# A change to a kernel

A Trainium2 kernel in Tile for eight cores. Each change is traced through the code before it is run; then its result is given, and at the end why.

## The inputs

From the reference program:

~~~python
D_MODEL = 2048
BATCH = 1
SEQ = 512
DEPTH = 1
D_MIX = D_MODEL
NSA_WIDTH = D_MIX // 2
NSA_HEAD_DIM = 64
NSA_HEADS = NSA_WIDTH // NSA_HEAD_DIM
NSA_KV_HEADS = 4
NSA_GROUP = NSA_HEADS // NSA_KV_HEADS
NSA_KV_WIDTH = NSA_KV_HEADS * NSA_HEAD_DIM
CMP_BLOCK = 32
CMP_STRIDE = 16
CMP_HIDDEN = 4 * NSA_HEAD_DIM
SEL_BLOCK = 64
SEL_TOP = 8
SEL_BONUS = 1.0e4
WINDOW = 512
Q_BLOCK = 128
HGRN_WIDTH = D_MIX - NSA_WIDTH
HGRN_HEAD_DIM = 128
HGRN_HEADS = HGRN_WIDTH // HGRN_HEAD_DIM
HGRN_CHUNK = 64
EPS = 1e-6
NEG_INF = -1e30
IN_SPLITS = [NSA_WIDTH] + [NSA_KV_WIDTH] * 6 + [3 * NSA_HEADS, NSA_WIDTH] + [HGRN_WIDTH] * 4
D_IN = sum(IN_SPLITS)
kernel_name = "hymba_nsa_hgrn2_layer"
_drawn_inputs = setup_float32
def setup_float32(seed: int = 0) -> dict:
    key = jax.random.key(0)
    ks = jax.random.split(key, 16)
    nrm = lambda k, shape, s: jax.random.normal(k, shape, dtype=jnp.float32) * s
    gain = lambda k, shape: 1.0 + nrm(k, shape, 0.02)
    return {
        "x": nrm(ks[0], (BATCH, SEQ, D_MODEL), 1.0),
        "norm_in": gain(ks[1], (DEPTH, D_MODEL)),
        "w_in": nrm(ks[2], (DEPTH, D_MODEL, D_IN), D_MODEL ** -0.5),
        "cmp_pe_k": nrm(ks[3], (DEPTH, CMP_BLOCK, NSA_HEAD_DIM), 0.1),
        "cmp_w1_k": nrm(ks[4], (DEPTH, CMP_BLOCK * NSA_HEAD_DIM, CMP_HIDDEN), (CMP_BLOCK * NSA_HEAD_DIM) ** -0.5),
        "cmp_w2_k": nrm(ks[5], (DEPTH, CMP_HIDDEN, NSA_HEAD_DIM), CMP_HIDDEN ** -0.5),
        "cmp_pe_v": nrm(ks[6], (DEPTH, CMP_BLOCK, NSA_HEAD_DIM), 0.1),
        "cmp_w1_v": nrm(ks[7], (DEPTH, CMP_BLOCK * NSA_HEAD_DIM, CMP_HIDDEN), (CMP_BLOCK * NSA_HEAD_DIM) ** -0.5),
        "cmp_w2_v": nrm(ks[8], (DEPTH, CMP_HIDDEN, NSA_HEAD_DIM), CMP_HIDDEN ** -0.5),
        "lower_bounds": nrm(ks[9], (DEPTH + 1, HGRN_WIDTH), 0.1),
        "nsa_out_norm": gain(ks[10], (DEPTH, NSA_WIDTH)),
        "hgrn_out_norm": gain(ks[11], (DEPTH, HGRN_WIDTH)),
        "w_out": nrm(ks[12], (DEPTH, D_MIX, D_MODEL), D_MIX ** -0.5),
        "final_norm": gain(ks[13], (D_MODEL,)),
    }
def setup_float32(seed=0):
    import zlib
    import numpy as np
    out = dict(_drawn_inputs(seed))
    spreads = {}
    factors = {'norm_in': 2.769,
     'cmp_pe_k': 8.0,
     'nsa_out_norm': 32.608,
     'hgrn_out_norm': 31.459,
     'final_norm': 7.692,
     'cmp_pe_v': 4.57}
    for name, (base, spread) in spreads.items():
        noise = np.random.default_rng([zlib.crc32(name.encode()), seed]).standard_normal(out[name].shape)
        drawn = base * np.exp(spread * noise) if base else spread * noise
        out[name] = __import__('jax').numpy.asarray(drawn.astype(out[name].dtype))
    for name, factor in factors.items():
        out[name] = (out[name] * factor).astype(out[name].dtype)
    return out
def setup_inputs():
    return {k: jnp.asarray(v).astype(jnp.bfloat16) for k, v in setup_float32(0).items()}
~~~

## The kernel

This version passes the check below. Parts that the changes do not touch are left out, as marked.

~~~python
import numpy as np
import ml_dtypes
import concourse.bass as bass
from concourse import mybir
BF = mybir.dt.bfloat16
F32 = mybir.dt.float32
ACT = mybir.ActivationFunctionType
ALU = mybir.AluOpType
AX = mybir.AxisListType
S = 512
D = 2048
NT = 4
NK = 16
NEG = -1e30
EPS = 1e-6
def input_shard_spec():
    return {}
def _consts():
    p = np.arange(128)[:, None]
    f = np.arange(128)[None, :]
    ident = (p == f).astype(np.float32)
    m1 = np.where(f > p, NEG, 0.0)
# ... lines 23 to 34 left out
    for l in range(7):
        L = 1 << l
# ... lines 37 to 57 left out
def _slopes():
    s = (2.0 ** (-8.0 * np.arange(1, 17) / 16)).astype(np.float32)
    hi = s.astype(ml_dtypes.bfloat16)
    lo = (s - hi.astype(np.float32)).astype(ml_dtypes.bfloat16)
    out = np.zeros((8, NT, 2, 32), ml_dtypes.bfloat16)
    for c in range(8):
        for h in range(2):
            out[c, :, h, 0] = hi[2 * c + h]
            out[c, :, h, 1] = lo[2 * c + h]
    return out.reshape(8, NT * 64)
def kernel(tc, ins, outs):
    nc = tc.nc
    pid = nc.sync.partition_id()
    grp = pid // 2
    apid = nc.scalar.partition_id()
    sp = nc.sync
    aq = nc.scalar
    w_in = ins["w_in"][0]
    GRP = [list(range(8))]
    idn, cpk = _consts()
# ... lines 78 to 81 left out
    with tc.sbuf_pool(name="sb", bufs=1) as sb, tc.sbuf_pool(name="wk", bufs=3) as wk, \
            tc.psum_pool(name="ps", bufs=1) as ps:
        NB = {"mm": 3, "st": 2, "ob": 2, "pm": 1}
        def bank(tag="mm", dt=F32):
            return ps.tile([128, 512 if dt == F32 else 1024], dt, name=tag, tag=tag, bufs=NB[tag])
        mhalf = sb.tile([128, 8], F32, name="mhalf")
        nc.gpsimd.memset(mhalf[:], -0.5)
        def rpow(dst, src):
            nc.gpsimd.tensor_tensor(dst, src, mhalf[:, 0:src.shape[1]], op=ALU.pow)
        identt = sb.tile([128, 128], BF, name="identt")
        ident = identt[:]
        sp.dma_start(out=ident, in_=idram[:, :])
        rows = sb.tile([128, 128], BF, name="rows")
        nc.vector.memset(rows[:], 0.0)
        grow = sb.tile([128, 128], BF, name="grow")
        nc.vector.memset(grow[:], 0.0)
        sp.dma_start(out=grow[0:16, :], in_=ins["norm_in"][0].rearrange("(k p) -> k p", p=128))
        aq.dma_start(out=rows[32:48, :], in_=ins["cmp_pe_k"][0].rearrange("(j h) d -> j (h d)", h=2))
        aq.dma_start(out=rows[64:80, :], in_=ins["cmp_pe_v"][0].rearrange("(j h) d -> j (h d)", h=2))
        aq.dma_start(out=rows[96:98, :], in_=ins["lower_bounds"][:, bass.ds(apid * 128, 128)])
        aq.dma_start(out=rows[98:99, :], in_=ins["nsa_out_norm"][:, bass.ds(apid * 128, 128)])
        aq.dma_start(out=rows[99:100, :], in_=ins["hgrn_out_norm"][:, bass.ds(apid * 128, 128)])
        xtt = sb.tile([128, NT * 8 * 258], BF, name="xtt", tag="xt")
        xt = xtt[:, 0:NT * D].rearrange("p (i d) -> p i d", i=NT)
        x2 = ins["x"][0].rearrange("(i p) d -> p i d", p=128)
        def wload(tile, c0, off, n):
            sp.dma_start(out=tile[:, :, c0:c0 + n],
                         in_=w_in[:, bass.ds(off, n)].rearrange("(k p) c -> p k c", p=128))
        wT1 = sb.tile([128, NK, 128], BF, name="wT1")
        wT2 = sb.tile([128, NK, 128], BF, name="wT2")
        wT3 = sb.tile([128, NK, 128], BF, name="wT3")
        wT4 = sb.tile([128, NK, 128], BF, name="wT4")
        wT5 = sb.tile([128, NK, 128], BF, name="wT5")
        wN1 = sb.tile([128, NK, 262], BF, name="wN1")
        wN2 = sb.tile([128, NK, 256], BF, name="wN2")
        for i in range(2):
            sp.dma_start(out=xt[:, i, :], in_=x2[:, i, :])
        wload(wT5, 0, pid * 128 + 4656, 128)
        for i in range(2, NT):
            sp.dma_start(out=xt[:, i, :], in_=x2[:, i, :])
        wload(wT2, 0, grp * 64 + 1536, 64)
        wload(wT2, 64, grp * 64 + 2048, 64)
        wload(wT3, 0, pid * 128, 128)
        maug = sb.tile([128, NT, 64], BF, name="maug")
        sp.dma_start(out=maug[:].rearrange("p i c -> p (i c)"), in_=sdram[bass.ds(pid, 1), :].to_broadcast([128, NT * 64]))
        maug4 = maug[:].rearrange("p i (h c) -> p i h c", h=2)
        kaug = [sb.tile([128, 512], BF, name=f"kaug{b}") for b in range(2)]
        kcaug = sb.tile([128, 128], BF, name="kcaug")
        nc.gpsimd.memset(kcaug[0:64, :], 0.0)
        sp.dma_start(out=kaug[0][64:72, :], in_=adram[:, 0:512])
        sp.dma_start(out=kaug[1][64:72, :], in_=adram[:, 512:1024])
        sp.dma_start(out=kcaug[64:72, :], in_=adram[:, 1024:1152])
        cp = sb.tile([128, 128 * 2 + 128 + 512 + 1024], BF, name="cp")
        sp.dma_start(out=cp[:, 0:896], in_=cdram[:, 0:896])
        wload(wT4, 0, pid * 128 + 3632, 128)
        wload(wT1, 0, grp * 64 + 1024, 64)
        wload(wT1, 64, grp * 64 + 1280, 64)
        m1 = cp[:, 0:128]
        m2 = cp[:, 128:256]
        mc1 = cp[:, 256:384].rearrange("p (i n) -> p i n", i=NT)
        mc2 = cp[:, 384:896]
        hm = cp[:, 896:1920].rearrange("p (l t) -> p l t", l=8)
        wload(wN1, 0, grp * 64 + 1792, 64)
        wload(wN1, 64, grp * 64 + 2304, 64)
        wload(wN1, 128, pid * 6 + 2560, 6)
        wload(wN1, 134, pid * 128 + 2608, 128)
        sp.dma_start(out=cp[:, 896:1920], in_=cdram[:, 896:1920])
        w1 = sb.tile([128, 2, NK, 256], BF, name="w1", tag="w1")
        sp.dma_start(out=w1[:, 0], in_=ins["cmp_w1_k"][0].rearrange("(k p) c -> p k c", p=128))
        sp.dma_start(out=w1[:, 1], in_=ins["cmp_w1_v"][0].rearrange("(k p) c -> p k c", p=128))
        w2 = sb.tile([128, 2, 128], BF, name="w2")
        sp.dma_start(out=w2[:, :, 0:64], in_=ins["cmp_w2_k"][0].rearrange("(k p) c -> p k c", p=128))
        sp.dma_start(out=w2[:, :, 64:128], in_=ins["cmp_w2_v"][0].rearrange("(k p) c -> p k c", p=128))
        wload(wN2, 0, pid * 128 + 5680, 128)
        wload(wN2, 128, pid * 128 + 6704, 128)
        wo = sb.tile([128, NK, 256], BF, name="wo")
        wod = ins["w_out"][0].rearrange("(a r p) c -> p r a c", a=2, p=128)
        wo4 = wo[:].rearrange("p (r a) c -> p r a c", a=2)
        for a in range(2):
            sp.dma_start(out=wo4[:, :, a, :], in_=wod[:, :, a, bass.ds(pid * 256, 256)])
        xres = sb.tile([128, NT, 256], BF, name="xres")
        sp.dma_start(out=xres[:], in_=x2[:, :, bass.ds(pid * 256, 256)])
        fbc = sb.tile([128, 256], BF, name="fbc")
        sp.dma_start(out=fbc[:], in_=ins["final_norm"][None, bass.ds(pid * 256, 256)].to_broadcast([128, 256]))
        pg = bank("ob", BF)
        nc.tensor.transpose(pg[:, 0:128], grow[:], ident)
        gcol = sb.tile([128, 16, 1], F32, name="gcol")
        nc.vector.tensor_copy(gcol[:, :, 0], pg[:, 0:16])
        pr = bank("pm", BF)
        nc.tensor.transpose(pr[:, 0:128], rows[:], ident)
        cols = sb.tile([128, 128], BF, name="cols")
        nc.vector.tensor_copy(cols[:], pr[:, 0:128])
        dl = sb.tile([128, 1], F32, name="dl")
        nc.vector.tensor_tensor(dl[:], cols[:, 96:97], cols[:, 97:98], op=ALU.subtract)
        ogn = sb.tile([128, 2], F32, name="ogn")
        nc.vector.tensor_copy(ogn[:], cols[:, 98:100])
        thl = sb.tile([128, 1], F32, name="thl")
        nc.scalar.activation(thl[:], dl[:], ACT.Tanh, scale=0.5)
        fB = sb.tile([128, 1], F32, name="fB")
        fA = sb.tile([128, 1], F32, name="fA")
        fnB = sb.tile([128, 1], F32, name="fnB")
        nc.vector.tensor_scalar(fB[:], thl[:], -0.25, 0.25, op0=ALU.mult, op1=ALU.add)
        nc.vector.tensor_scalar(fA[:], fB[:], -1.0, 1.0, op0=ALU.mult, op1=ALU.add)
        nc.vector.tensor_scalar(fnB[:], fB[:], -1.0, None, op0=ALU.mult)
        hT = sb.tile([128, NK, S], BF, name="hT", tag="hT")
        bf_ = bank()
        ss2 = sb.tile([128, NT, 2], F32, name="ss2")
        def transpose_x(i):
            ti = slice(i * 128, (i + 1) * 128)
            for g in range(2):
                pt = bank("st" if g else "mm", BF)
                for k in range(8):
                    kk = 8 * g + k
                    nc.tensor.transpose(pt[:, k * 128:(k + 1) * 128], xt[:, i, kk * 128:(kk + 1) * 128], ident)
                nd = 4 if g else 8
                nc.vector.tensor_tensor(hT[:, 8 * g:8 * g + nd, ti], pt[:, 0:nd * 128].rearrange("p (k t) -> p k t", t=128),
                                        gcol[:, 8 * g:8 * g + nd, :].to_broadcast([128, nd, 128]), op=ALU.mult)
                for k in range(nd, 8):
                    nc.scalar.activation(hT[:, 8 * g + k, ti], pt[:, k * 128:(k + 1) * 128], ACT.Copy,
                                         scale=gcol[:, 8 * g + k, :])
        def squares(i):
            for g in range(2):
                jk = wk.tile([128, 1024], BF, name="junk", tag="junk" if i < 3 else "junkv", bufs=2 if i < 3 else 1)
                xs = xt[:, i, g * 1024:(g + 1) * 1024]
                if i < 3:
                    nc.scalar.activation(jk[:], xs, ACT.Square, accum_out=ss2[:, i, g:g + 1])
                else:
                    nc.vector.scalar_tensor_tensor(jk[:], xs, 1.0, xs, op0=ALU.mult, op1=ALU.mult,
                                                   accum_out=ss2[:, i, g:g + 1])
        def first(i):
            ti = slice(i * 128, (i + 1) * 128)
            for k in range(NK):
                nc.tensor.matmul(bf_[:, ti], lhsT=wT5[:, k, :], rhs=hT[:, k, ti], start=(k == 0), stop=(k == NK - 1))
        ss = sb.tile([128, NT], F32, name="ss")
        rstd = sb.tile([128, NT], F32, name="rstd")
        nrA = sb.tile([128, NT, 3], F32, name="nrA")
        hrstd = sb.tile([128, NT], F32, name="hrstd")
        rh = sb.tile([128, 2, NT], BF, name="rh")
        rbc = sb.tile([128, S], F32, name="rbc")
        def statistics():
            nc.vector.tensor_tensor(ss[:], ss2[:, :, 0], ss2[:, :, 1], op=ALU.add)
            nc.vector.tensor_scalar(rstd[:], ss[:], 1.0 / D, EPS, op0=ALU.mult, op1=ALU.add)
            for q, w in enumerate((4.0 / 64, 4.0 / 128, 4.0 * EPS)):
                nc.vector.tensor_scalar(nrA[:, :, q], rstd[:], w, None, op0=ALU.mult)
            yield
            rpow(rstd[:], rstd[:])
            yield
            nc.vector.tensor_scalar(hrstd[:], rstd[:], 0.5, None, op0=ALU.mult)
            nc.vector.tensor_copy(rh[:, 0, :], rstd[:])
            nc.vector.tensor_tensor(rh[:, 1, :], rstd[:], rh[:, 0, :], op=ALU.subtract)
            yield
        def broadcast_rstd():
            rb = bank("pm")
            for i in range(NT):
                for q in range(2):
                    nc.tensor.matmul(rb[:, i * 128:(i + 1) * 128], lhsT=rh[:, q, i:i + 1].to_broadcast([128, 128]),
                                     rhs=ident, start=(q == 0), stop=(q == 1))
            yield
            nc.vector.tensor_copy(rbc[:], rb[:])
            yield
        def projT(w, evac):
            b = bank()
            for k in range(NK):
                nc.tensor.matmul(b[:], lhsT=w[:, k, :], rhs=hT[:, k, :], start=(k == 0), stop=(k == NK - 1))
                if k % 4 == 3:
                    yield
            yield from evac(b)
        Ks, Qs = [], []
        for l in range(9):
            kb = sb.tile([128, S], BF, name=f"kb{l}")
            qb = sb.tile([128, S], BF, name=f"qb{l}")
            if 0 < l < 7:
                nc.gpsimd.memset(kb[:], 0.0)
            if l < 7:
                nc.gpsimd.memset(qb[:], 0.0)
            Ks.append(kb)
            Qs.append(qb)
        fz = sb.tile([128, S], F32, name="fz")
        th = sb.tile([128, S], F32, name="th")
        ff = sb.tile([128, S], F32, name="ff")
        KS = sb.tile([128, S], F32, name="KS")
        qh = sb.tile([128, S], F32, name="qh")
        QP = sb.tile([128, S], F32, name="QP")
        qhb = sb.tile([128, S], BF, name="qhb")
        def evac_f():
            nc.vector.tensor_tensor(fz[:], bf_[:], rbc[:], op=ALU.mult)
            yield
            nc.scalar.activation(th[:], fz[:], ACT.Tanh, scale=0.5)
            yield
            nc.vector.tensor_scalar(ff[:], th[:], fB[:], fA[:], op0=ALU.mult, op1=ALU.add)
            yield
        def evac_ks():
            nc.gpsimd.tensor_scalar(KS[:], th[:], fnB[:], fB[:], op0=ALU.mult, op1=ALU.add)
            yield
        def evac_q(b):
            nc.vector.tensor_tensor(qh[:], b[:], rbc[:], op=ALU.mult)
            yield
            nc.vector.tensor_tensor(QP[:], qh[:], ff[:], op=ALU.mult)
            yield
        def evac_qhb():
            nc.scalar.activation(qhb[:], qh[:], ACT.Copy)
            yield
        def evac_k(b):
            for a in range(2):
                nc.vector.tensor_tensor(kaug[a][0:64, :], b[64 * a:64 * a + 64, :], rbc[64 * a:64 * a + 64, :], op=ALU.mult)
            yield
        qaug = [sb.tile([128, S], BF, name=f"qaug{h}") for h in range(2)]
        def evac_qa(b):
            for h in range(2):
                nc.vector.scalar_tensor_tensor(qaug[h][0:64, :], b[64 * h:64 * h + 64, :], 0.125,
                                               rbc[64 * h:64 * h + 64, :], op0=ALU.mult, op1=ALU.mult)
            yield
        def augrows(nr, i0, i1):
            pm = bank("pm", BF)
            for i in range(i0, i1):
                nc.tensor.transpose(pm[0:64, i * 128:(i + 1) * 128], maug[:, i, :], ident)
            yield
            for h in range(2):
                nc.vector.tensor_copy(qaug[h][64:64 + nr, i0 * 128:i1 * 128], pm[32 * h:32 * h + nr, i0 * 128:i1 * 128])
            yield
        kcB = [sb.tile([128, 264], BF, name=f"kcB{b}") for b in range(2)]
        kcA = [sb.tile([128, 256], BF, name=f"kcA{b}") for b in range(2)]
        for a in range(2):
            nc.gpsimd.tensor_copy(kcA[a][:, 248:256], cols[:, 32 + 32 * a:40 + 32 * a])
            nc.gpsimd.tensor_copy(kcB[a][:, 256:264], cols[:, 40 + 32 * a:48 + 32 * a])
        def evac_c(b):
            for a in range(2):
                src = b[64 * a:64 * a + 64, :].rearrange("p (s e) -> p e s", e=2)
                r = rbc[64 * a:64 * a + 64, :].rearrange("p (s e) -> p e s", e=2)
                for e in range(2):
                    nc.vector.tensor_tensor(kcB[a][64 * e:64 * e + 64, 0:256], src[:, e, :], r[:, e, :], op=ALU.mult)
                nc.vector.tensor_copy(kcA[a][:, 0:248], kcB[a][:, 0:248])
            yield
        Tl = [ff]
        def halves(l):
            L = 1 << l
            return [t[:].rearrange("p (b h t) -> p b h t", h=2, t=L) for t in (QP, KS, Qs[l], Ks[l])]
        def double_q(l):
            q3, _, qd, _ = halves(l)
            nc.scalar.activation(qd[:, :, 1, :], q3[:, :, 1, :], ACT.Copy)
            yield
            if l < 8:
                nb = S // (2 << l)
                t3 = Tl[l][:, 0:2 * nb].rearrange("p (b h) -> p b h", h=2)
                nc.vector.tensor_tensor(q3[:, :, 1, :], q3[:, :, 1, :], t3[:, :, 0:1].to_broadcast([128, nb, 1 << l]), op=ALU.mult)
                T2 = sb.tile([128, nb], F32, name=f"T{l}")
                nc.vector.tensor_tensor(T2[:], t3[:, :, 0], t3[:, :, 1], op=ALU.mult)
                Tl.append(T2)
                yield
        def double_k(l):
            _, k3, _, kd = halves(l)
            if l == 0:
                nc.scalar.activation(Ks[0][:], KS[:], ACT.Copy)
            else:
                nc.scalar.activation(kd[:, :, 0, :], k3[:, :, 0, :], ACT.Copy)
            yield
            if l < 8:
                nb = S // (2 << l)
                t3 = Tl[l][:, 0:2 * nb].rearrange("p (b h) -> p b h", h=2)
                nc.gpsimd.tensor_tensor(k3[:, :, 0, :], k3[:, :, 0, :], t3[:, :, 1:2].to_broadcast([128, nb, 1 << l]), op=ALU.mult)
                yield
        nm = sb.tile([128, NT, 2, 3], F32, name="nm")
        def rowmax(i, h, a):
            ti = slice(i * 128, (i + 1) * 128)
            n = (i + 1) * 128
            lg = bank("st")
            nc.tensor.matmul(lg[:, 0:n], lhsT=qaug[h][0:66, ti], rhs=kaug[a][0:66, 0:n], start=True, stop=False)
            nc.tensor.matmul(lg[:, i * 128:n], lhsT=ident, rhs=m1, start=False, stop=True)
            yield
            nc.vector.tensor_reduce(nm[:, i, h, a:a + 1], lg[:, 0:n], axis=AX.X, op=ALU.max)
            yield
        A7, A8, AM = {}, {}, {}
        def cross7(c):
            bk = bank("st")
            nc.tensor.matmul(bk[:, 0:128], lhsT=Ks[7][:, (c - 1) * 128:c * 128], rhs=Qs[7][:, c * 128:(c + 1) * 128], start=True, stop=True)
            A7[c] = sb.tile([128, 128], BF, name=f"a7{c}")
            yield
            nc.scalar.activation(A7[c][:], bk[:, 0:128], ACT.Copy)
            yield
        def cross8(s):
            bk = bank("st")
            nc.tensor.matmul(bk[:, 0:256], lhsT=Ks[8][:, s * 128:(s + 1) * 128], rhs=Qs[8][:, 256:512], start=True, stop=True)
            A8[s] = sb.tile([128, 256], BF, name=f"a8{s}")
            yield
            nc.scalar.activation(A8[s][:], bk[:, 0:256], ACT.Copy)
            yield
        def within(c, g):
            cs = slice(c * 128, (c + 1) * 128)
            if g == 0:
                AM[c] = sb.tile([128, 8, 128], BF, name=f"am{c}")
            bk = bank("st")
            for l4 in range(4):
                l = g * 4 + l4
                kk = Ks[0] if l == 7 else Ks[l]
                qq = qhb if l == 7 else Qs[l]
                nc.tensor.matmul(bk[:, l4 * 128:(l4 + 1) * 128], lhsT=kk[:, cs], rhs=qq[:, cs], start=True, stop=True)
            yield
            nc.vector.tensor_tensor(AM[c][:, g * 4:(g + 1) * 4, :], bk[:].rearrange("p (l t) -> p l t", l=4),
                                    hm[:, g * 4:(g + 1) * 4, :], op=ALU.mult)
            yield
        hids = []
        def compress(a, hh):
            if not hids:
                hids.append(bank("ob"))
            hid = hids[0]
            o = (a * 2 + hh) * 32
            for j in range(NK):
                src = kcA if j < 8 else kcB
                nc.tensor.matmul(hid[:, o:o + 32], lhsT=w1[:, a, j, hh * 128:(hh + 1) * 128],
                                 rhs=src[a][:, j:j + 249:8], start=(j == 0), stop=(j == NK - 1))
            yield
        def gelu():
            hb = sb.tile([128, 4, 1], F32, name="hb")
            hid3 = hids[0][:, 0:128].rearrange("p (a n) -> p a n", a=4)
            nc.vector.tensor_copy(hb[:], hid3[:, :, 31:32])
            u = sb.tile([128, 4, 31], F32, name="u")
            nc.vector.tensor_tensor(u[:], hid3[:, :, 0:31], hb[:].to_broadcast([128, 4, 31]), op=ALU.add)
            u2 = sb.tile([128, 4, 31], F32, name="u2")
            nc.vector.tensor_tensor(u2[:], u[:], u[:], op=ALU.mult)
            nc.vector.tensor_scalar(u2[:], u2[:], 0.044715, 1.0, op0=ALU.mult, op1=ALU.add)
            nc.vector.tensor_tensor(u2[:], u2[:], u[:], op=ALU.mult)
            yield
            nc.scalar.activation(u2[:], u2[:], ACT.Tanh, scale=0.7978845608028654)
            yield
            nc.vector.scalar_tensor_tensor(ge[:, :, 0:31], u2[:], 1.0, u[:], op0=ALU.add, op1=ALU.mult)
            yield
        ge = sb.tile([128, 4, 128], BF, name="ge")
        nc.gpsimd.memset(ge[:], 0.0)
        vcaug = sb.tile([128, 65], BF, name="vcaug")
        nc.gpsimd.memset(vcaug[:, 64:65], 1.0)
        def kvcompressed():
            kcp = bank("pm")
            for hh in range(2):
                nc.tensor.matmul(kcp[:, 0:31], lhsT=w2[:, hh, :], rhs=ge[:, hh, 0:31], start=(hh == 0), stop=(hh == 1))
            for hh in range(2):
                nc.tensor.matmul(kcp[:, 64:128], lhsT=ge[:, 2 + hh, :], rhs=w2[:, hh, 64:128], start=(hh == 0), stop=(hh == 1))
            yield
            nc.vector.tensor_scalar(kcaug[0:64, 0:31], kcp[0:64, 0:31], 0.5, None, op0=ALU.mult)
            nc.vector.tensor_scalar(vcaug[:, 0:64], kcp[:, 64:128], 0.5, None, op0=ALU.mult)
            yield
        vaug = [sb.tile([128, NT, 65], BF, name=f"vaug{a}") for a in range(2)]
        for a in range(2):
            nc.gpsimd.memset(vaug[a][:, :, 64:65], 1.0)
        sza = sb.tile([128, NT, 128], F32, name="sza")
        gt = sb.tile([128, NT, 6], F32, name="gt")
        szh = sb.tile([128, NT, 128], F32, name="szh")
        vh = sb.tile([128, NT, 128], BF, name="vh")
        def rowmax_c(i0, i1):
            lgc = bank("st")
            for i in range(i0, i1):
                for h in range(2):
# ... lines 433 to 445 left out
        def natural1(i):
# ... lines 447 to 455 left out
            tz = wk.tile([128, 128], F32, name="tz", tag="tz")
# ... lines 457 to 461 left out
        mixT = [sb.tile([128, 2, 128], BF, name=f"mixT{i}") for i in range(NT)]
        mall = sb.tile([128, NT, 8, 256], BF, name="mall", tag="w1")
        yall = sb.tile([128, NT, 8, 258], BF, name="yall", tag="xt")
        out2 = outs[0][0].rearrange("(i p) d -> p i d", p=128)
        mxs = {}
        def natural2(i):
# ... lines 468 to 474 left out
            tz = wk.tile([128, 128], F32, name="tz", tag="tz")
# ... lines 476 to 479 left out
        def hgrn(c):
# ... lines 481 to 489 left out
            sq = wk.tile([128, 128], F32, name="sq", tag="sq")
            s1 = wk.tile([128, 1], F32, name="s1", tag="s1")
# ... lines 492 to 494 left out
            oz = wk.tile([128, 128], F32, name="ozh", tag="ozh")
            nc.vector.tensor_tensor(oz[:], ob[:, 0:128], szh[:, c, :], op=ALU.mult)
            st = wk.tile([128, 1], F32, name="sth", tag="sth")
# ... lines 498 to 501 left out
            mx = wk.tile([128, 128], BF, name="mxh", tag="mxh", bufs=4)
# ... lines 503 to 505 left out
        def mixed(i):
            pm = bank("pm", BF)
            for kind in range(2):
                nc.tensor.transpose(pm[:, kind * 128:(kind + 1) * 128], mxs[(i, kind)][:], ident)
            yield
            nc.vector.tensor_tensor(mixT[i][:], pm[:, 0:256].rearrange("p (a t) -> p a t", a=2),
                                    ogn[:].rearrange("p (a o) -> p a o", o=1).to_broadcast([128, 2, 128]), op=ALU.mult)
            yield
            inc = cc.remote_dma_broadcast_einops(mall[:, i], mixT[i][:].rearrange("p a t -> p (a t)"),
                                                 remote_sem=cc.sems[i], repeat="R p f -> S p R f")
            cc.wait_inc(cc.sems[i], inc, acquire=[mall[:, i]])
            yield
        def scores(i, u):
# ... lines 519 to 533 left out
            pT = wk.tile([128, 512], BF, name="pT", tag="pT", bufs=6)
# ... lines 535 to 552 left out
        def combine(i):
            o3 = obs[i][:, 0:390].rearrange("p (b d) -> p b d", b=6)
            sc6 = wk.tile([128, 6, 1], F32, name="sc6", tag="sc6")
            nc.vector.tensor_scalar(sc6[:], o3[:, :, 64:65], 1e-30, None, op0=ALU.max)
            nc.vector.reciprocal(sc6[:], sc6[:])
            nc.vector.tensor_tensor(sc6[:, :, 0], sc6[:, :, 0], gt[:, i, :], op=ALU.mult)
            o6 = wk.tile([128, 6, 64], F32, name="o6", tag="o6")
# ... lines 560 to 562 left out
            oc = wk.tile([128, 2, 64], F32, name="oc", tag="oc")
            nc.vector.tensor_tensor(oc[:], o6[:, :, 0, :], o6[:, :, 1, :], op=ALU.add)
            nc.vector.tensor_tensor(oc[:], oc[:], o6[:, :, 2, :], op=ALU.add)
            sq = wk.tile([128, 128], F32, name="sq", tag="sq")
            s2 = wk.tile([128, 2], F32, name="s2", tag="s2")
            for h in range(2):
                nc.vector.scalar_tensor_tensor(sq[:, h * 64:(h + 1) * 64], oc[:, h, :], 1.0, oc[:, h, :], op0=ALU.mult,
                                               op1=ALU.mult, accum_out=s2[:, h:h + 1])
            st = wk.tile([128, 2], F32, name="sta", tag="sta")
            nc.vector.tensor_scalar(st[:], s2[:], nrA[:, i, 0:1], nrA[:, i, 2:3], op0=ALU.mult, op1=ALU.add)
            yield
            rpow(st[:], st[:])
            yield
            mx = wk.tile([128, 128], BF, name="mxa", tag="mxa", bufs=4)
# ... lines 577 to 581 left out
        def project(i):
            b = bank()
            nc.tensor.matmul(b[:, 0:256], lhsT=ident, rhs=xres[:, i, :], start=True, stop=False)
            for k in range(NK):
                r, a = k // 2, k % 2
                nc.tensor.matmul(b[:, 0:256], lhsT=mall[:, i, r, a * 128:(a + 1) * 128], rhs=wo[:, k, :],
                                 start=False, stop=(k == NK - 1))
                if k % 4 == 3:
                    yield
            ys = wk.tile([128, 258], BF, name="ys", tag="ys", bufs=4)
            sfp = wk.tile([128, 1], F32, name="sfp", tag="sfp", bufs=2)
            jy = wk.tile([128, 256], BF, name="jy", tag="jy", bufs=2)
            nc.scalar.activation(jy[:], b[:, 0:256], ACT.Square, accum_out=sfp[:])
            yield
            nc.vector.tensor_tensor(ys[:, 0:256], b[:, 0:256], fbc[:], op=ALU.mult)
            nc.vector.tensor_copy(ys[:, 256:257], sfp[:])
            nc.vector.tensor_tensor(ys[:, 257:258], sfp[:], ys[:, 256:257], op=ALU.subtract)
            yield
            inc = cc.remote_dma_broadcast_einops(yall[:, i], ys[:], remote_sem=cc.sems[4 + i],
# ... lines 601 to 603 left out
        def finish(i):
            sf = wk.tile([128, 1], F32, name="sf", tag="sf")
            nc.vector.tensor_reduce(sf[:], yall[:, i, :, 256:258], axis=AX.XY, op=ALU.add)
            nc.vector.tensor_scalar(sf[:], sf[:], 1.0 / D, EPS, op0=ALU.mult, op1=ALU.add)
            yield
            rpow(sf[:], sf[:])
            yield
            of = wk.tile([128, 8, 256], BF, name="of", tag="of", bufs=2)
            nc.vector.tensor_scalar(of[:], yall[:, i, :, 0:256], sf[:], None, op0=ALU.mult)
            sp.dma_start(out=out2[:, i, :], in_=of[:].rearrange("p r c -> p (r c)"))
            yield
        T = {}
        BONUS = (12.0, 8.0, 4.0, 0.0)
        PRIO = {}
        AT0 = 16.7
        def task(key, gen, segs, deps=(), at=0.0, take=(), give=()):
            segs = [(x[0], x[1], list(x[2]) if len(x) > 2 else []) for x in segs]
            segs[0][2].extend(deps)
            T[key] = dict(gen=gen, segs=segs, at=at, take=take, give=give)
        def chunks(pe, *post, rest=()):
            return [("PE", pe)] * 4 + list(post)
        E = mybir.EngineType
        with tc.manual_schedule(engines={E.PE, E.Activation, E.DVE}):
            squares(0)
            transpose_x(0)
            transpose_x(1)
            squares(1)
            first(0)
            transpose_x(2)
            first(1)
            transpose_x(3)
            squares(2)
            squares(3)
            first(2)
            first(3)
        def nothing():
            yield
        R4 = range(NT)
        task("bf", nothing, [("none", 0.0)], take=[(0, "mm")])
        task("stat", statistics, [("DVE", 0.5), ("Pool", 1.0), ("DVE", 0.4)], at=AT0 + 2.7)
        task("rb", broadcast_rstd, [("PE", 0.5), ("DVE", 0.6)], deps=["stat"], take=[(0, "pm")], give=[(1, "rb", "pm")])
        task("evf", evac_f, [("DVE", 0.62), ("ACT", 0.55), ("DVE", 0.46)], deps=["rb", "bf"], give=[(0, "bf", "mm")])
        task("ks", evac_ks, [("Pool", 0.8)], deps=[("evf", 1)])
        MM = dict(take=[(0, "mm")])
        task("Tk", lambda: projT(wT2, evac_k), chunks(1.05, ("DVE", 1.2, ["rb"])), at=AT0, give=[(4, "Tk", "mm")], **MM)
        task("Tqa", lambda: projT(wT3, evac_qa), chunks(1.05, ("DVE", 1.2, ["rb"])), at=19.9, give=[(4, "Tqa", "mm")], **MM)
        task("aug2", lambda: augrows(2, 0, NT), [("PE", 0.26), ("DVE", 0.66)], at=20.3, take=[(0, "pm")], give=[(1, "aug2", "pm")])
        task("Tq", lambda: projT(wT4, evac_q), chunks(1.05, ("DVE", 0.6, ["rb"]), ("DVE", 0.6, ["evf"])), at=23.8,
             give=[(4, "Tq", "mm")], **MM)
        task("qhb", evac_qhb, [("ACT", 0.52)], deps=[("Tq", 4)])
        for l in range(9):
            task(("dq", l), lambda l=l: double_q(l), [("ACT", 0.31)] + [("DVE", (0.67, 0.54, 0.47)[l] if l < 3 else 0.42)] * (l < 8),
                 deps=[("dq", l - 1)] if l else ["Tq"])
            task(("dk", l), lambda l=l: double_k(l), [("ACT", 0.31 if l else 0.5)] + [("Pool", 0.57 if l else 0.79)] * (l < 8),
                 deps=[("dk", l - 1), ("dq", l - 1)] if l else ["ks"])
        task("Tc", lambda: projT(wT1, evac_c), chunks(1.05, ("DVE", 1.9, ["rb"])), at=26.7, give=[(4, "Tc", "mm")], **MM)
        for i in R4:
            for h in range(2):
                for a in range(2):
                    k = ("pu", i, h, a)
                    task(k, lambda i=i, h=h, a=a: rowmax(i, h, a), [("PE", 0.066 * (i + 2)), ("DVE", 0.06 + 0.134 * (i + 1))],
                         deps=["Tk", "Tqa", "aug2"], take=[(0, "st")], give=[(1, k, "st")])
        for q in range(4):
            task(("cmp", q), lambda q=q: compress(q // 2, q % 2), [("PE", 0.35)], deps=["Tc"], at=38.6 if q < 2 else 41.6,
                 take=[(0, "ob")] if q == 0 else ())
        task("gelu", gelu, [("DVE", 1.25), ("ACT", 0.2), ("DVE", 0.2)], deps=[("cmp", q) for q in range(4)], give=[(0, ("cmp", 0), "ob")])
        task("kvc", kvcompressed, [("PE", 0.1), ("DVE", 0.24)], deps=["gelu"], take=[(0, "pm")], give=[(1, "kvc", "pm")])
        GR = [(0, 2), (2, 4)]
        for g, (i0, i1) in enumerate(GR):
            task(("lgc", g), lambda i0=i0, i1=i1: rowmax_c(i0, i1), [("PE", 0.14), ("DVE", 0.8)],
                 deps=["kvc", "aug2"] + [("pu", i, h, a) for i in range(i0, i1) for h in range(2) for a in range(2)],
                 take=[(0, "st")], give=[(1, ("lgc", g), "st")])
            task(("aug8", g), lambda i0=i0, i1=i1: augrows(8, i0, i1), [("PE", 0.13), ("DVE", 0.4)], deps=[("lgc", g)],
                 take=[(0, "pm")], give=[(1, ("aug8", g), "pm")])
        for c in (1, 3):
            task(("x7", c), lambda c=c: cross7(c), [("PE", 0.07), ("ACT", 0.16)], deps=[("dq", 7), ("dk", 7)],
                 take=[(0, "st")], give=[(1, ("x7", c), "st")])
        for q in range(2):
            task(("x8", q), lambda q=q: cross8(q), [("PE", 0.13), ("ACT", 0.26)], deps=[("dq", 8), ("dk", 8)],
                 take=[(0, "st")], give=[(1, ("x8", q), "st")])
        for c in R4:
            for g in range(2):
                task(("am", c, g), lambda c=c, g=g: within(c, g), [("PE", 0.26), ("DVE", 0.6)],
                     deps=[("dq", 3), ("dk", 3)] if g == 0 else [("dq", 6), ("dk", 6), "qhb"],
                     at=37.0, take=[(0, "st")], give=[(1, ("am", c, g), "st")])
        for i in R4:
            task(("n1", i), lambda i=i: natural1(i), chunks(0.54, ("ACT", 0.8, ["stat"]), ("DVE", 0.27)), at=33.4, give=[(5, ("n1", i), "mm")], **MM)
            task(("n2", i), lambda i=i: natural2(i), chunks(0.52, ("ACT", 0.5, ["stat"]), ("DVE", 0.2)), at=46.5, give=[(5, ("n2", i), "mm")], **MM)
        for i in R4:
            d = [("am", i, 0), ("am", i, 1), ("n2", i)]
            if i in (1, 3):
                d += [("x7", i), ("n2", i - 1)]
            if i >= 2:
                d += [("x8", 0), ("x8", 1), ("n2", 0), ("n2", 1)]
            task(("hg", i), lambda i=i: hgrn(i), [("PE", 0.066 * (8 + (i % 2) + 2 * (i >= 2))), ("ACT", 0.25), ("DVE", 0.4), ("Pool", 0.5), ("DVE", 0.2)],
                 deps=d, take=[(0, "ob")], give=[(2, ("hg", i), "ob")])
            for u in (4, 0, 1, 2, 3):
                task(("S", i, u), lambda i=i, u=u: scores(i, u), [("PE", 0.26 if u == 4 else 0.066 * (i + 2)), ("ACT", 0.26 if u == 4 else 0.06 + 0.105 * (i + 1))],
                     deps=[("aug8", i // 2)], take=[(0, "st"), (1, "pt")], give=[(1, ("S", i, u), "st")])
                task(("V", i, u), lambda i=i, u=u: values(i, u), [("PE", 0.07 if u == 4 else 0.035 * (i + 1))],
                     deps=[("S", i, u)] + ([("V", i, 4)] if u != 4 else []) + [("n1", j) for j in range(i + 1)],
                     take=[(0, "ob")] if u == 4 else (), give=[(0, ("S", i, u), "pt")])
            task(("cb", i), lambda i=i: combine(i), [("DVE", 1.1), ("DVE", 1.25), ("Pool", 0.66), ("DVE", 0.4)],
                 deps=[("n1", i)] + [("V", i, u) for u in range(5)], give=[(0, ("V", i, 4), "ob")])
            task(("mx", i), lambda i=i: mixed(i), [("PE", 0.14), ("DVE", 0.34), ("Pool", 0.15), ("DMA", 1.5), ("x", 1.0)],
                 deps=[("cb", i), ("hg", i)], take=[(0, "pm")], give=[(1, ("mx", i), "pm")])
            task(("pj", i), lambda i=i: project(i), chunks(0.52, ("ACT", 0.36), ("DVE", 0.6), ("Pool", 0.15), ("x", 0.2), ("DMA", 1.5), ("x", 1.2)),
                 deps=[("mx", i)], at=50.8, give=[(5, ("pj", i), "mm")], **MM)
            task(("fin", i), lambda i=i: finish(i), [("DVE", 0.3), ("Pool", 0.5), ("DVE", 0.66), ("x", 1.0), ("DMA", 1.56)], deps=[("pj", i)])
        def lat(a, b):
            return 0.1 if a == b or a in ("Pool", "ACT", "x", "DMA") else 0.2
        rank, succ = {}, {}
        for k, x in T.items():
            for n, (e, d, dep) in enumerate(x["segs"]):
                dep = [p if p not in T else (p, len(T[p]["segs"]) - 1) for p in dep]
                dep = [p if isinstance(p, tuple) and p[0] in T else (p[0], p[1]) for p in dep]
                if n:
                    dep.append((k, n - 1))
# ... lines 722 to 724 left out
        def get_rank(q):
            if q not in rank:
                (k, n) = q
                e, d, _ = T[k]["segs"][n]
                tail = max([get_rank(s_) + lat(e, T[s_[0]]["segs"][s_[1]][0]) for s_ in succ.get(q, ())], default=0.0)
                rank[q] = d + tail + (BONUS[k[1]] if k[0] == "fin" and n == 0 else 0.0) - PRIO.get(k, 0.0)
            return rank[q]
        free = {"mm": [0.0] * 3, "st": [0.0] * 2, "ob": [0.0] * 2, "pm": [0.0], "pt": [0.0] * 6}
        eng = {"PE": AT0, "DVE": AT0 + 2.7, "ACT": AT0 + 2.7, "Pool": 0.0, "DMA": 0.0}
# ... lines 734 to 772 left out
~~~

## The check

Each version is built for the chip and then run in the instruction-level simulator with its race detector on. The run must end, and the outputs must be finite and agree with the reference within bounds. A version can fail by a data race, a semaphore race, a deadlock, NaN or inf, wrong values, a read of memory that it has not written, or a refusal by the build. The simulator fills memory that was never written with NaN and refuses most reads of bytes that still belong to an earlier tile. Tile gives a tile its slot at its first write; tiles of one tag take their slots in the order in which the code first writes them, while other ready work may be reordered; a deadlock over slots is found when the kernel is built.

## Change 1, to the kernel above

~~~diff
--- before.py
+++ after.py
@@ -114,11 +114,11 @@
         wT5 = sb.tile([128, NK, 128], BF, name="wT5")
         wN1 = sb.tile([128, NK, 262], BF, name="wN1")
         wN2 = sb.tile([128, NK, 256], BF, name="wN2")
-        for i in range(2):
+        for i in range(NT):
             sp.dma_start(out=xt[:, i, :], in_=x2[:, i, :])
-        wload(wT5, 0, pid * 128 + 4656, 128)
-        for i in range(2, NT):
-            sp.dma_start(out=xt[:, i, :], in_=x2[:, i, :])
+        for g in range(2):
+            sp.dma_start(out=wT5[:, 8 * g:8 * g + 8, :],
+                         in_=w_in[g * 1024:(g + 1) * 1024, bass.ds(pid * 128 + 4656, 128)].rearrange("(k p) c -> p k c", p=128))
         wload(wT2, 0, grp * 64 + 1536, 64)
         wload(wT2, 64, grp * 64 + 2048, 64)
         wload(wT3, 0, pid * 128, 128)
@@ -167,22 +167,23 @@
         nc.tensor.transpose(pg[:, 0:128], grow[:], ident)
         gcol = sb.tile([128, 16, 1], F32, name="gcol")
         nc.vector.tensor_copy(gcol[:, :, 0], pg[:, 0:16])
-        pr = bank("pm", BF)
-        nc.tensor.transpose(pr[:, 0:128], rows[:], ident)
         cols = sb.tile([128, 128], BF, name="cols")
-        nc.vector.tensor_copy(cols[:], pr[:, 0:128])
         dl = sb.tile([128, 1], F32, name="dl")
-        nc.vector.tensor_tensor(dl[:], cols[:, 96:97], cols[:, 97:98], op=ALU.subtract)
         ogn = sb.tile([128, 2], F32, name="ogn")
-        nc.vector.tensor_copy(ogn[:], cols[:, 98:100])
         thl = sb.tile([128, 1], F32, name="thl")
-        nc.scalar.activation(thl[:], dl[:], ACT.Tanh, scale=0.5)
         fB = sb.tile([128, 1], F32, name="fB")
         fA = sb.tile([128, 1], F32, name="fA")
         fnB = sb.tile([128, 1], F32, name="fnB")
-        nc.vector.tensor_scalar(fB[:], thl[:], -0.25, 0.25, op0=ALU.mult, op1=ALU.add)
-        nc.vector.tensor_scalar(fA[:], fB[:], -1.0, 1.0, op0=ALU.mult, op1=ALU.add)
-        nc.vector.tensor_scalar(fnB[:], fB[:], -1.0, None, op0=ALU.mult)
+        def columns():
+            pr = bank("pm", BF)
+            nc.tensor.transpose(pr[:, 0:128], rows[:], ident)
+            nc.vector.tensor_copy(cols[:], pr[:, 0:128])
+            nc.vector.tensor_tensor(dl[:], cols[:, 96:97], cols[:, 97:98], op=ALU.subtract)
+            nc.vector.tensor_copy(ogn[:], cols[:, 98:100])
+            nc.scalar.activation(thl[:], dl[:], ACT.Tanh, scale=0.5)
+            nc.vector.tensor_scalar(fB[:], thl[:], -0.25, 0.25, op0=ALU.mult, op1=ALU.add)
+            nc.vector.tensor_scalar(fA[:], fB[:], -1.0, 1.0, op0=ALU.mult, op1=ALU.add)
+            nc.vector.tensor_scalar(fnB[:], fB[:], -1.0, None, op0=ALU.mult)
         hT = sb.tile([128, NK, S], BF, name="hT", tag="hT")
         bf_ = bank()
         ss2 = sb.tile([128, NT, 2], F32, name="ss2")
@@ -193,25 +194,24 @@
                 for k in range(8):
                     kk = 8 * g + k
                     nc.tensor.transpose(pt[:, k * 128:(k + 1) * 128], xt[:, i, kk * 128:(kk + 1) * 128], ident)
-                nd = 4 if g else 8
+                nd = 3 if g else 8
                 nc.vector.tensor_tensor(hT[:, 8 * g:8 * g + nd, ti], pt[:, 0:nd * 128].rearrange("p (k t) -> p k t", t=128),
                                         gcol[:, 8 * g:8 * g + nd, :].to_broadcast([128, nd, 128]), op=ALU.mult)
                 for k in range(nd, 8):
                     nc.scalar.activation(hT[:, 8 * g + k, ti], pt[:, k * 128:(k + 1) * 128], ACT.Copy,
                                          scale=gcol[:, 8 * g + k, :])
-        def squares(i):
+        def squares(i, eng):
             for g in range(2):
-                jk = wk.tile([128, 1024], BF, name="junk", tag="junk" if i < 3 else "junkv", bufs=2 if i < 3 else 1)
+                jk = wk.tile([128, 1024], BF, name="junk", tag=f"junk{eng}", bufs=1)
                 xs = xt[:, i, g * 1024:(g + 1) * 1024]
-                if i < 3:
+                if eng == 0:
                     nc.scalar.activation(jk[:], xs, ACT.Square, accum_out=ss2[:, i, g:g + 1])
                 else:
-                    nc.vector.scalar_tensor_tensor(jk[:], xs, 1.0, xs, op0=ALU.mult, op1=ALU.mult,
-                                                   accum_out=ss2[:, i, g:g + 1])
-        def first(i):
-            ti = slice(i * 128, (i + 1) * 128)
-            for k in range(NK):
-                nc.tensor.matmul(bf_[:, ti], lhsT=wT5[:, k, :], rhs=hT[:, k, ti], start=(k == 0), stop=(k == NK - 1))
+                    (nc.vector if eng == 1 else nc.gpsimd).scalar_tensor_tensor(
+                        jk[:], xs, 1.0, xs, op0=ALU.mult, op1=ALU.mult, accum_out=ss2[:, i, g:g + 1])
+        def first(g, c0, c1):
+            for k in range(8 * g, 8 * g + 8):
+                nc.tensor.matmul(bf_[:, c0:c1], lhsT=wT5[:, k, :], rhs=hT[:, k, c0:c1], start=(k == 0), stop=(k == NK - 1))
         ss = sb.tile([128, NT], F32, name="ss")
         rstd = sb.tile([128, NT], F32, name="rstd")
         nrA = sb.tile([128, NT, 3], F32, name="nrA")
@@ -301,9 +301,6 @@
             yield
         kcB = [sb.tile([128, 264], BF, name=f"kcB{b}") for b in range(2)]
         kcA = [sb.tile([128, 256], BF, name=f"kcA{b}") for b in range(2)]
-        for a in range(2):
-            nc.gpsimd.tensor_copy(kcA[a][:, 248:256], cols[:, 32 + 32 * a:40 + 32 * a])
-            nc.gpsimd.tensor_copy(kcB[a][:, 256:264], cols[:, 40 + 32 * a:48 + 32 * a])
         def evac_c(b):
             for a in range(2):
                 src = b[64 * a:64 * a + 64, :].rearrange("p (s e) -> p e s", e=2)
@@ -367,7 +364,7 @@
             yield
         def within(c, g):
             cs = slice(c * 128, (c + 1) * 128)
-            if g == 0:
+            if c not in AM:
                 AM[c] = sb.tile([128, 8, 128], BF, name=f"am{c}")
             bk = bank("st")
             for l4 in range(4):
@@ -615,7 +612,7 @@
         T = {}
         BONUS = (12.0, 8.0, 4.0, 0.0)
         PRIO = {}
-        AT0 = 16.7
+        AT0 = 16.0
         def task(key, gen, segs, deps=(), at=0.0, take=(), give=()):
             segs = [(x[0], x[1], list(x[2]) if len(x) > 2 else []) for x in segs]
             segs[0][2].extend(deps)
@@ -623,19 +620,23 @@
         def chunks(pe, *post, rest=()):
             return [("PE", pe)] * 4 + list(post)
         E = mybir.EngineType
+        SQ = (0, 0, 0, 0)
         with tc.manual_schedule(engines={E.PE, E.Activation, E.DVE}):
-            squares(0)
             transpose_x(0)
             transpose_x(1)
-            squares(1)
-            first(0)
             transpose_x(2)
-            first(1)
+            squares(0, SQ[0])
             transpose_x(3)
-            squares(2)
-            squares(3)
-            first(2)
-            first(3)
+            for i in range(1, NT):
+                squares(i, SQ[i])
+            first(0, 0, 384)
+            columns()
+            for a in range(2):
+                nc.gpsimd.tensor_copy(kcA[a][:, 248:256], cols[:, 32 + 32 * a:40 + 32 * a])
+                nc.gpsimd.tensor_copy(kcB[a][:, 256:264], cols[:, 40 + 32 * a:48 + 32 * a])
+            first(1, 0, 384)
+            first(0, 384, 512)
+            first(1, 384, 512)
         def nothing():
             yield
         R4 = range(NT)
@@ -664,7 +665,7 @@
                     task(k, lambda i=i, h=h, a=a: rowmax(i, h, a), [("PE", 0.066 * (i + 2)), ("DVE", 0.06 + 0.134 * (i + 1))],
                          deps=["Tk", "Tqa", "aug2"], take=[(0, "st")], give=[(1, k, "st")])
         for q in range(4):
-            task(("cmp", q), lambda q=q: compress(q // 2, q % 2), [("PE", 0.35)], deps=["Tc"], at=38.6 if q < 2 else 41.6,
+            task(("cmp", q), lambda q=q: compress(q // 2, q % 2), [("PE", 0.35)], deps=["Tc"] + [("cmp", 0)] * (q > 0), at=38.6 if q < 2 else 41.6,
                  take=[(0, "ob")] if q == 0 else ())
         task("gelu", gelu, [("DVE", 1.25), ("ACT", 0.2), ("DVE", 0.2)], deps=[("cmp", q) for q in range(4)], give=[(0, ("cmp", 0), "ob")])
         task("kvc", kvcompressed, [("PE", 0.1), ("DVE", 0.24)], deps=["gelu"], take=[(0, "pm")], give=[(1, "kvc", "pm")])
~~~

### Trace

1. The diff, hunk by hunk.
- Loads: `xt` comes in one loop over four tiles. `wT5` arrives by two DMAs, 8 k-slices each.
- Columns: the `rows` transpose through tag `pm`, with its DVE and ACT ops on `cols`, `dl`, `ogn`, `thl`, `fB`, `fA`, `fnB`, moves into `columns()`. The tiles stay declared above.
- `transpose_x`: DVE takes 3 of the second 8 slices instead of 4, ACT takes 5.
- `squares(i, eng)`: tag `junk{eng}`, bufs 1.
- `first(g, c0, c1)`: half of K over a column range of `bf_`.
- The Pool copies into `kcA`/`kcB` tails move into the manual block.
- `within`: `if c not in AM`.
- `AT0` becomes 16.0; `SQ` is all zero; the block order is new; `cmp` tasks 1 to 3 depend on task 0.

2. Loads. For g=0, `w_in[0:1024, ...]` under `"(k p) c -> p k c"` gives [128, 8, 128] with k 0..7, into `wT5[:, 0:8, :]`. For g=1, rows 1024..2047 give local k 0..7, into slices 8..15. Slice 8+k holds rows 1024+128k+p, which is 128(8+k)+p, the placement that one `wload` gave. The last column offset is 7*128+4656+128 = 5680, where `wN2` begins, so it is in bounds. Both writes are disjoint, and all four `xt` tiles are still filled.

3. Does anything read the moved columns before `columns()` writes them? Readers are `evac_f` (`fB`, `fA`), `evac_ks` (`fnB`, `fB`), `mixed` (`ogn`) and the `kcA`/`kcB` copies. The first three run only as tasks, issued after the block. The copies stand directly after `columns()`. Inside `columns()`, `cols` is copied from `pr` before `dl` and `ogn`, then `thl`, `fB`, `fA`, `fnB` follow in data order. No printed reader comes earlier. `rows` is memset and loaded by `aq` before all this, and `grow` with `gcol` keeps its old place, ahead of `transpose_x`.

4. The compression inputs. `kcA[a][:, 248:256]` and `kcB[a][:, 256:264]` are written by Pool from `cols`, both SBUF, so Pool's ban on PSUM is respected. `evac_c` writes `kcA` 0:248 and `kcB` 0:256. `compress` reads `j:j+249:8`: for j=0 columns 0..248, for j=7 columns 7..255 of `kcA`; for j=8 columns 8..256 and for j=15 columns 15..263 of `kcB`. All are covered. Pool is not in the manual engine set, but these dependencies are traced through the tiles, so moving Pool work cannot drop them.

5. `transpose_x` with nd = 3. DVE writes `hT` slices 8, 9, 10; the ACT loop `range(3, 8)` writes 11..15. Together with 0..7 from g=0, all sixteen are covered. The PSUM view is `pt[:, 0:384]` as [128, 3, 128], and `gcol[:, 8:11, :]` broadcasts to the same shape. ACT and DVE both read one bank. The Trainium skill's PSUM page says such simultaneous reads collide, but the ops share one tile and Tile serializes same-bank pairs of two engines, so the division at 3 rather than 4 brings no new access kind.

6. Does the new order deadlock over `mm` slots? The first writes are now x0, x1, x2, x3 and then `bf_`. With three slots, x3 waits for x0's tile, and `bf_` waits for x1's. Those g=0 tiles are released by one DVE multiply each (nd = 8), issued before anything on DVE that waits for `first`. `bf_ = bank()` earlier claims nothing until its first matmul. For `st`, two slots: x2 waits for x0's DVE multiply and five ACT copies; x3 for x1's. ACT's order is copies 0, 1, 2, squares 0, copies 3, squares 1..3. Each wait points backward, so no cycle forms here.

7. The `pm` slot and `columns()`. PE order: all transposes, `first(0, 0, 384)`, the `rows` transpose, `first(1, 0, 384)`, then the last quarter. DVE's copy of `pr` waits for the transpose; the transpose waits for nothing later on DVE. `thl` on ACT waits for `dl` and follows squares 3, which need only `xt`; `fB` on DVE waits for `thl`. The later `rb` and `aug2` tiles of `pm` wait for the `pr` copy, already issued. That is acyclic, and PE need not wait for `thl`.

8. Does splitting K damage accumulation in `bf_`? `first(0, 0, 384)` starts at k=0 and leaves the group open at k=7. The intervening transpose writes tag `pm`, another bank since two live tiles never share one. So its flags cannot touch `bf_`. `first(1, 0, 384)` adds k 8..15 and stops. Only then does `first(0, 384, 512)` start, clearing the bank's bits. The Trainium skill's PSUM page says `first_mm` clears bits and not data, so the 384 finished columns stay. Then k 8..15 adds to the last 128. Each output is 384 or 128 fp32, at most 1536 bytes, within the bank. The dangerous order, a start between the two halves of columns 0..383, does not occur.

9. Inputs to those matmuls: columns 0..383 need `transpose_x` 0..2, columns 384..511 need 3. All precede, and the RAW dependency covers both ACT and DVE slices.

10. Squares. `SQ = (0, 0, 0, 0)`, so only the ACT branch is traced; the Pool variant is dead code. Eight writes fill `ss2[:, i, g]` for i 0..3, g 0..1, all read by `statistics`, which is issued later. Successive `junk0` tiles at one slot are all ACT, in order; each wait is on an earlier ACT instruction. Tag space falls from 3*2048 to 2048 bytes per partition, so space cannot be lost. The squares still read `xtt` before `yall` takes the `xt` slot, and that release depends on all accessors.

11. `within`. If g=1 comes first for some c, the old test would have met a missing key; the new one creates `AM[c]` once whichever comes first. The halves `g*4:(g+1)*4` are disjoint, and `hg` depends on both.

12. `cmp` dependencies. For q>0 the list holds `("cmp", 0)`, already a key in `T`, so it becomes `(("cmp", 0), 0)`; the second comprehension leaves it so. For q=0, `[("cmp", 0)] * False` is empty. No cycle in ranks: task 0 depends only on `Tc`. The call that creates `hids` is now always the one with the `ob` take. The four groups in `hid` use disjoint ranges of 32 and each completes in one segment.

13. Does `AT0` = 16.0 alter the order harmfully? It only shifts modelled times and some `at` values. Dependencies, takes and gives still gate issue. Tags such as `sta` or `sfp`, with 3 or 2 slots, could matter if many tasks interleaved. The list scheduler's body (lines 734 to 772) and parts of `combine`, `hgrn` and `project` are left out, so the exact order is not established.

14. Weighing. No printed line yields a fault. The riskiest new access is the split accumulation in `bf_` around the `rows` transpose; it is closed by `first(1, 0, 384)` preceding `first(0, 384, 512)` and by the separate `pm` bank. The remaining doubt is the reshuffled task order, whose deciding lines are unseen. The forecast is a pass.

Verdict before the run: it passes the check (chance of passing: 88 in 100).

### Result

The version passed the check.

## Why change 1 passed

A near version read memory that it had not written, or went out of bounds:

~~~text
concourse.bass_interp.WorkerFailure: Worker process crashed during simulation: 1 (exit code 1), 2 (exit code 1), 3 (exit code 1), 4 (exit code 1), 5 (exit code 1), 6 (exit code 1), 7 (exit code 1), 8 (exit code 1)
Worker 1 raised RuntimeError: Attempt to read data for sbuf tensor cols_176 (id: 29) accessed memory that's uninitialized
(The other workers' errors are in this exception's `raised`, and on stderr.)
~~~

From that version to this one:

~~~diff
--- before.py
+++ after.py
@@ -302,7 +302,4 @@
         kcB = [sb.tile([128, 264], BF, name=f"kcB{b}") for b in range(2)]
         kcA = [sb.tile([128, 256], BF, name=f"kcA{b}") for b in range(2)]
-        for a in range(2):
-            nc.gpsimd.tensor_copy(kcA[a][:, 248:256], cols[:, 32 + 32 * a:40 + 32 * a])
-            nc.gpsimd.tensor_copy(kcB[a][:, 256:264], cols[:, 40 + 32 * a:48 + 32 * a])
         def evac_c(b):
             for a in range(2):
@@ -634,7 +631,10 @@
                 squares(i, SQ[i])
             first(0, 0, 384)
+            columns()
+            for a in range(2):
+                nc.gpsimd.tensor_copy(kcA[a][:, 248:256], cols[:, 32 + 32 * a:40 + 32 * a])
+                nc.gpsimd.tensor_copy(kcB[a][:, 256:264], cols[:, 40 + 32 * a:48 + 32 * a])
+            first(1, 0, 384)
             first(0, 384, 512)
-            columns()
-            first(1, 0, 384)
             first(1, 384, 512)
         def nothing():
~~~

The rule comes from the language behind the code: Tile records dependencies in the order in which instructions are traced, so a read traced before its write gets no edge to that write. This change delays every write of `cols` into `columns()`, so each reader must be traced after that call.

In the near version the two `nc.gpsimd.tensor_copy` lines still stood after the `kcA` and `kcB` allocations, before `columns()` was called. Nothing had yet written `cols`, and the run stopped: "Attempt to read data for sbuf tensor cols_176 (id: 29) accessed memory that's uninitialized". The message names only the tensor, but those copies are the only lines shown that read `cols` ahead of `columns()`. Here they follow `columns()`, whose `nc.vector.tensor_copy(cols[:], pr[:, 0:128])` comes first. In the earlier kernel that copy was traced inline, above them.

The same diff moves `first(1, 0, 384)` ahead of `first(0, 384, 512)`. In the near version the second start came between the K halves of columns 0 to 383. By the Trainium skill's PSUM page it clears the whole bank's written bits on the quadrants written, so k 8 would overwrite the partial sums of k 0 to 7, and k 9 to 15 would add to k 8 alone. That effect was not run: the read of `cols` failed first. The passing order finishes columns 0 to 383 before the next start.

On a chip. No chip run of this version is shown, and a pass in the simulator leaves that open.

The trace in hindsight. Steps 3 and 8 decided it: the order of `columns()` against its readers, and of the two starts in `bf_`. Step 4 is false where it says "so moving Pool work cannot drop them": a read traced ahead of the write has no dependency to keep, and the near version had those very copies before the write of `cols`. Its column counts are right. Step 13 rested on left-out lines of the list scheduler and of `combine`, `hgrn` and `project`; the pass settles that doubt for this order in the simulator only. The trace forecast no fault, and the run showed none.

To carry over. When setup is wrapped in a function that is called later, check that every reader of its tiles is traced after the call. When a PSUM accumulation is split, check that no other start in that bank and quadrant falls between its halves.
